# A change to a kernel

A Trainium2 kernel in raw Bass. Each change is traced through the code before it is run; then its result is given, and at the end why.

## The inputs

From the reference program:

~~~python
D_MODEL = 1024
BATCH = 1
SEQ = 256
DEPTH = 2
N_MIXERS = 4
ALPHA = (2 * DEPTH) ** 0.25
BETA = (8 * DEPTH) ** -0.25
LN_EPS = 1e-5
ML_HEADS = 4
ML_DV = D_MODEL // ML_HEADS
ML_DK = ML_DV // 2
ML_CHUNK = 64
ML_IN = 2 * ML_HEADS * ML_DK + 2 * D_MODEL + 4 * ML_HEADS
GLA_HEADS = 4
GLA_DK = D_MODEL // 2 // GLA_HEADS
GLA_DV = D_MODEL // GLA_HEADS
GLA_RANK = 16
GLA_TAU = 16.0
GLA_CHUNK = 32
GLA_IN = 2 * GLA_HEADS * GLA_DK + 2 * D_MODEL + 2 * GLA_RANK
LRU_WIDTH = D_MODEL
LRU_BLOCKS = 4
LRU_BW = LRU_WIDTH // LRU_BLOCKS
CONV_WIDTH = 4
LRU_C = 8.0
LRU_IN = 2 * LRU_WIDTH
MLA_HEADS = 8
MLA_NOPE = 128
MLA_ROPE = 64
MLA_DV = 128
MLA_Q_RANK = 384
MLA_KV_RANK = 256
MLA_IN = MLA_Q_RANK + MLA_KV_RANK + MLA_ROPE
ROPE_THETA = 10000.0
Q_BLOCK = 128
N_EXPERTS = 16
EXPERT_FF = 1024
CAPACITY_FACTOR = 2
N_MLSTM = (DEPTH - 0 + N_MIXERS - 1) // N_MIXERS
N_GLA = (DEPTH - 1 + N_MIXERS - 1) // N_MIXERS
N_LRU = (DEPTH - 2 + N_MIXERS - 1) // N_MIXERS
HEAD_DIM = 64
def setup_inputs(seed=0):
    out = dict(first_inputs(seed))
    for name, value in second_inputs(seed + 1).items():
        if name != "x":
            out[name + "_2"] = value
    for name, value in third_inputs(seed + 2).items():
        if name != "x":
            out[name + "_3"] = value
    return out
def setup_inputs(seed=0):
    import zlib
    import numpy as np
    out = dict(_drawn_inputs(seed))
    spreads = {}
    factors = {'mlstm_norm_g': 3.41,
     'gla_norm_g': 3.893,
     'l0_norm_g_2': 4.005,
     'l0_nsa_gate_b_2': 5.298,
     'l0_cmp_pe_k_2': 8.0,
     'mem_norm_g_2': 8.0,
     'pool_scale_3': 2.822,
     'c_w_in_3': 5.794,
     'c_w_out_3': 5.714,
     'rel_bias_3': 8.0,
     'final_norm_3': 2.789}
    for name, (base, spread) in spreads.items():
        noise = np.random.default_rng([zlib.crc32(name.encode()), seed]).standard_normal(out[name].shape)
        drawn = base * np.exp(spread * noise) if base else spread * noise
        out[name] = jnp.asarray(drawn.astype(out[name].dtype))
    for name, factor in factors.items():
        out[name] = (out[name] * factor).astype(out[name].dtype)
    return out
~~~

## The kernel

This version passes the check below. Parts that the changes do not touch are left out, as marked.

~~~python
import math
from contextlib import ExitStack, contextmanager
import numpy as np
import concourse.bass as bass
from concourse import mybir
F32 = mybir.dt.float32
F32R = mybir.dt.float32r
I32 = mybir.dt.int32
ALU = mybir.AluOpType
ACT = mybir.ActivationFunctionType
AX = mybir.AxisListType.X
P = 128
T = 256
TT = T // P
# ... lines 15 to 20 left out
RING = 9
HIGHS = 2 * (SLOTS - RING)
# ... lines 23 to 28 stand in the diff
EXTRA = (6, 7, 8)
SPLIT, SPLITS = 4, 13
# ... lines 31 to 33 left out
E, CAP, FF = 16, 2 * T // 16, 1024
QUADS = E * CAP // P
EQ = P // CAP
HD = 64
# ... lines 38 to 46 left out
    at, cols = {}, 0
# ... lines 48 to 51 left out
        at[name] = (cols, n)
# ... lines 53 to 55 left out
    at, cols = const_layout()
# ... lines 57 to 94 left out
class Machine:
    def __init__(self, nc, ctx, consts):
# ... lines 97 to 105 left out
        at, self.at = nc.sbuf_base - 4 * total, {}
# ... lines 107 to 124 left out
        self.ps = ctx.enter_context(nc.psum_tensor("accumulators", [P, 8, BANK], F32))
# ... lines 126 to 143 left out
        self.units, self.pieces = [], []
# ... lines 145 to 164 left out
    def const(self, name, shape=None, rows=P):
        a, n = self.layout[name]
        v = self.cst[0:rows, a:a + n]
        return v
# ... lines 169 to 171 left out
        after = self.free_at[slot]
        self.loads[slot] += 16 * len(parts)
        pieces = []
        at = 0
# ... lines 176 to 198 left out
        after = [free(k) for k in (slot, slot + 1)]
# ... lines 200 to 205 left out
        first, end = stream.ends(u)
        self.use_count = max(self.use_count, end)
        for k, at in ((slot, first), (slot + 1, end)):
# ... lines 209 to 242 left out
    def lows(self, dve, end):
        while self.lows_made < min(end, len(self.pieces)):
            p = self.pieces[self.lows_made]
            dve.wait_ge(self.high_ready, p.n + 1)
            dve.tensor_tensor(p.low(), p.raw(), p.high().bitcast(F32), ALU.subtract).then_inc(self.low_ready, 1)
            self.lows_made += 1
# ... lines 249 to 295 left out
        entries, before = self.entries, self.stages - 1
# ... lines 297 to 329 left out
    def __init__(self, n, stream, unit, start, size, buffer, after):
        self.n, self.stream, self.unit, self.start, self.size, self.buffer, self.after = n, stream, unit, start, size, buffer, after
# ... lines 332 to 340 left out
    def __init__(self, m, units, sizes=(), pairs=0, extra=()):
        self.pairs, self.extra = pairs, extra
        self.m, self.parts, self.n, self.begin = m, units, len(units), m.use_count
        self.slots, self.full, self.end, self.pieces = [], [], [], []
        for u, parts in enumerate(units):
            if u in extra:
                slot, full, end, pieces = m.add_extra(self, u)
            elif u < pairs:
                slot, full, end, pieces = m.add_pair(self, u)
            else:
                slot, full, end, pieces = m.add_unit(self, u, parts, sizes[u] if sizes else ())
            self.slots.append(slot)
            self.full.append(full)
            self.end.append(end)
            self.pieces.append(pieces)
        m.queue.append(self)
# ... lines 357 to 401 left out
        units, sizes, self.first, self.per, self.step, self.widths = [], [], [], [], [], []
# ... lines 403 to 424 left out
    def chunk(self, u, c):
        p, width = self.at(u, c), self.widths[u]
        a = c % self.step[u] * width
        return p.high()[:, a:a + width], p.low()[:, a:a + width]
# ... lines 429 to 438 left out
    units = [[(lambda slot: slot.rearrange("p (c n) -> p c n", c=2), wv[:, c:c + 2, :])] for c in range(0, rows // P, 2)]
# ... lines 440 to 442 left out
    units = [[(lambda slot: slot, w[q, a, e])] for q in range(QUADS) for w in ws for a in range(DC // 4) for e in range(EQ)][:-EQ]
    rows = wd.rearrange("(q e) (p c) n -> q c e p n", e=EQ, p=P)[QUADS - 1]
# ... lines 445 to 451 left out
    units = [[(lambda slot: slot.rearrange("p (c n) -> p c n", c=DC), w[:, :, u * T:(u + 1) * T])] for u in range(D_FF // T) for w in ws]
# ... lines 453 to 460 left out
    def link(ins):
        done[0] += 1
        ins.then_inc(sem, 1)
        eng.wait_ge(sem, done[0])
    return link
def bview(ap, axis, n):
    u = ap.unsqueeze(axis)
    shape = list(u.shape)
    shape[axis] = n
    return u.to_broadcast(shape)
class RmsTail:
    def __init__(self, m, scratch, gain=None, final=None, rows=None, out=None, eps=1e-6):
        self.m, self.gain, self.final, self.rows, self.out, self.eps = m, gain, final, rows, out, eps
        self.diagonal = [scratch[:, t * P:(t + 1) * P] for t in range(TT)]
        self.sums = m.small[:, 0:8].rearrange("p (r t h) -> p r t h", r=2, t=TT)
        self.rstd = m.small[:, 8:12].rearrange("p (r t) -> p r t", r=2)
        self.warm = m.small[:, 12:13]
        self.together = 4
# ... lines 479 to 534 left out
        ahead = 0
# ... lines 536 to 553 left out
        link = chain(dve, s["steps"])
# ... lines 555 to 604 left out
    def __init__(self, m, scratch, gain, final=None, rows=None, eps=1e-6):
        super().__init__(m, scratch, gain, final, rows, None, eps)
        self.factor, self.halved = m.small[:, 40:42], m.small[:, 42:44]
        self.rows_of = m.work[:, 2048:2304]
    def pair(self, c):
        bank = ((4, 5, 6, 7) if self.bank == 4 else (4, 5, 2, 3))[c // 2]
# ... lines 611 to 674 left out
        link = chain(dve, s["steps"])
# ... lines 676 to 699 left out
        sums = self.sums[:, 0 if self.final is None else 1]
# ... lines 701 to 718 left out
    def __init__(self, m, layer, i, norm, into, scratch=None, eps=1e-5):
        self.m, self.norm, self.into, self.scratch, self.eps = m, norm, into, scratch, eps
        self.rows = m.norm_rows[i]
# ... lines 722 to 846 left out
        link = chain(dve, s["router_steps"])
        sums = m.ps[:, 4, 0:2 * E]
# ... lines 849 to 954 left out
    def __init__(self, m, stream, chunks, lhs, tail, bank=0, hidden=None):
        self.m, self.stream, self.chunks, self.lhs, self.tail, self.bank, self.hidden = m, stream, chunks, lhs, tail, bank, hidden
        tail.bank = (bank + 4) % 8
# ... lines 958 to 967 left out
    def chunk(self, pe, i, order=(0, 1), before=None):
        self.begin(pe, i)
        for t in order:
            if before:
                before(i, t)
            for h in range(2):
                last = self.product(pe, i, t, h)
        last.then_inc(self.m.used, 1)
# ... lines 976 to 992 left out
    def lows(self, dve, i):
        self.m.lows(dve, self.stream.piece(i))
# ... lines 995 to 998 left out
    def vector(self, dve, s, add=1.0):
# ... lines 1000 to 1002 left out
    def __init__(self, m, stream, chunks, lhs, tail):
        self.m, self.stream, self.chunks, self.tail = m, stream, chunks, tail
        self.names = ["out_" + n for n in tail.names]
        self.out = Out(m, stream, chunks, lhs, tail)
# ... lines 1007 to 1055 left out
MLSTM_UNITS = tuple(((c, n),) for c, n in ((3072, 16), (0, 512), (512, 512), (1024, 512), (1536, 512), (2048, 512), (2560, 512)))
def mlstm_gate_bias(m):
    return m.small[0:MLSTM_UNITS[0][0][1], 140:141]
def mlstm(m, in_stream, out_stream, tail):
    GATES, Q, K, V, O = 0, 1, 2, 3, 5
    H, ar, w = ML_HEADS, m.arena, m.work
# ... lines 1062 to 1071 left out
    rows = w[0:H, 4096:4096 + 4 * T].rearrange("p (d k t) -> p d k t", d=2, k=2)
# ... lines 1073 to 1082 left out
    scores = m.ps[:, 4, :].rearrange("p (i n) -> p i n", i=4)
# ... lines 1084 to 1091 left out
    def chunk(i):
        return [m.work_r[:, (2 * i + k) * T:(2 * i + k + 1) * T] for k in range(2)]
    proj = Projection(m, in_stream, ("gates", "turned", "turned", "head_rows", "head_rows", "row_sigmoid", "row_sigmoid"),
                      {GATES: (G, gb), Q: q, K: keys, V: v_parts[0], V + 1: v_parts[1], O: o[0], O + 1: o[1]})
    n, tiles = len(MLSTM_UNITS), -(-m.column_count // P)
# ... lines 1097 to 1110 left out
            def ahead(eng):
                eng.wait_ge(s["sums_ready"], 2 * H)
                experts.load_extra(eng, EXTRA[0])
                eng.wait_ge(s["gated"], H)
                experts.load_extra(eng, EXTRA[2])
# ... lines 1116 to 1286 left out
            def limit(h):
                dve.wait_ge(s["scored"], h + 1)
                if h > 1:
                    dve.wait_ge(s["sums_ready"], 2 * h - 2)
                for d in range(2):
                    dve.scalar_tensor_tensor(Wt[h % 2][:, d, 1 - d:3 - d, :], spread[:, d, :].rearrange("p (k n) -> p k n", k=2), -1.0, bview(masks[:, d, :], 1, 2),
                                             ALU.mult, ALU.add).then_inc(s["limited"], 1)
            def weigh(h):
                dve.wait_ge(s["exp_done"], 6 * h + 6)
                for d in range(2):
                    W = Wt[h % 2][:, d]
                    dve.scalar_tensor_tensor(W, scores[:, d:d + 3, :], ML_DK ** -0.5, W, ALU.mult, ALU.mult).then_inc(s["weights_made"], 1)
# ... lines 1299 to 1326 left out
                dve.tensor_tensor(h_acc[h], h_acc[h], o[h // 2][:, :, h % 2 * ML_DV:(h % 2 + 1) * ML_DV], ALU.mult).then_inc(s["gated"], 1)
# ... lines 1328 to 1399 left out
    ar = m.arena
# ... lines 1401 to 1424 left out
    sums = (2, 6)
# ... lines 1426 to 1718 left out
def gla(m, in_stream, out_stream, tail):
    LOW, Q, K, V, Z = 0, 1, 2, 3, 5
    H, DK, DV, R = 4, P, 2 * P, GLA_RANK
    ar, w = m.arena, m.work
# ... lines 1723 to 1732 left out
    neg = [m.small[:, 6 * h:6 * h + 6].rearrange("p (d i) -> p d i", d=2) for h in range(H)]
# ... lines 1734 to 1736 left out
    gain, bias = m.columns["gla_norm_g"], m.columns["gla_gate_b"]
# ... lines 1738 to 1746 left out
    def chunk(i):
        return [m.work_r[:, (2 * i + k) * T:(2 * i + k + 1) * T] for k in range(2)]
    out = m.ps[:, 7, :].rearrange("p (t n) -> p t n", t=TT)
    proj = Projection(m, in_stream, ("low_rank", "turned", "turned", "plain", "plain", "row_silu", "row_silu"),
                      {LOW: lowT, Q: q, K: keys, V: v[0], V + 1: v[1], Z: z[0], Z + 1: z[1]})
# ... lines 1752 to 1767 left out
            def ahead(eng):
                eng.wait_ge(s["out_ready"], H)
                eng.wait_ge(s["gated"], H)
                for u in (EXTRA[0], EXTRA[2]):
                    experts.load_extra(eng, u)
# ... lines 1773 to 1948 left out
            def weigh(h):
                dve.wait_ge(s["off_ready"], 2 * h + 2)
                if h > 1:
                    dve.wait_ge(s["out_ready"], h - 1)
                for d in range(2):
                    keep = m.const("keep_fwd" if d == 0 else "keep_bwd")
                    dve.scalar_tensor_tensor(Wf[h % 2][:, d, 0:2, :], scores(d)[:, 0:2, :], DK ** -0.5, bview(keep, 1, 2), ALU.mult, ALU.mult).then_inc(s["weights_ready"], 1)
                dve.wait_ge(s["weights_ready"], 3 * h + 2)
                dve.tensor_tensor(Wf[h % 2][:, 0, 0:2, :], Wf[h % 2][:, 0, 0:2, :], Wf[h % 2][:, 1, 0:2, :], ALU.add).then_inc(s["weights_ready"], 1)
# ... lines 1958 to 1972 left out
                dve.tensor_tensor(h_acc[h], h_acc[h], z[h // 2][:, :, h % 2 * DV:(h % 2 + 1) * DV], ALU.mult).then_inc(s["gated"], 1)
# ... lines 1974 to 2025 left out
    def __init__(self, m, a, rows, tiles):
        self.m, self.a, self.rows, self.tiles = m, a, rows, tiles
        w = m.work
        self.bias = m.small[0:32, 56:56 + HEADS]
        self.line, self.bucket = w[0:HEADS, 3328:3840], w[0:32, 3840:4096]
        self.mem = m.arena[:, 5120:7168].rearrange("p (t n) -> p t n", t=TT)
        self.pieces = m.arena[:, 5120:7168].rearrange("p (k c n) -> p k c n", k=2, c=2)
        self.weights = [a[k].rearrange("(c p) n -> p c n", p=P) for k in ("l1_w_mem_kv_2", "l0_w_mem_kv_2")]
        self.late, self.early = w[:, 1024:2048], w[:, 5120:6144]
        self.kept = m.arena[:, 12288:13312]
        self.sin, self.cos, self.k, self.pos = (w[:, x:y] for x, y in ((0, 512), (512, 1024), (1024, 1536), (1536, 1792)))
        self.pos_i = m.place("positions", [P, T], I32, m.at["work"] + 4 * 2048)
        self.attn = [m.arena[:, 11520 + T * i:11520 + T * (i + 1)] for i in range(2)]
        self.ret = [m.keep[:, T * i:T * (i + 1)] for i in range(2)]
        self.ss = m.small[:, 54:56]
        self.gain = m.columns["mem_norm_g"]
# ... lines 2042 to 2132 left out
        link = chain(dve, s["angle_steps"])
# ... lines 2134 to 2146 left out
        freq, pos, sin, cos, k = self.m.const("freq"), self.pos, self.sin, self.cos, self.k
        link = chain(dve, s["angle_steps"], 1)
# ... lines 2149 to 2163 left out
class Projection:
# ... lines 2165 to 2167 left out
    def __init__(self, m, stream, kinds, places, cos=None, sin=None, tmp=None, half=()):
        self.m, self.stream, self.kinds, self.places = m, stream, kinds, places
        self.cos, self.sin, self.tmp, self.half = cos, sin, tmp, half
        self.scalar_count = [sum((k in self.SCALAR) + (k == "half_silu") for k in kinds[:u + 1]) for u in range(len(kinds))]
        self.vector_count = [sum(k in self.VECTOR for k in kinds[:u + 1]) for u in range(len(kinds))]
        self.swap_count = [sum(k == "swapped" for k in kinds[:u + 1]) for u in range(len(kinds))]
        self.rotated_count = [sum(k in ("swapped", "paired") for k in kinds[:u + 1]) for u in range(len(kinds))]
    def width(self, u):
        return self.stream.widths[u]
    def banks(self, u):
        return self.m.ps[:, 2 * (u % 2):2 * (u % 2) + 2, :]
# ... lines 2179 to 2182 left out
    def lows(self, dve, u, k):
        self.m.lows(dve, self.stream.at(u, 2 * k).n + 1 + LEAD)
    def quarter(self, pe, s, u, k):
# ... lines 2186 to 2190 left out
        for c in (2 * k, 2 * k + 1):
# ... lines 2192 to 2194 left out
            first, last_one = c == 0, c == DC - 1
# ... lines 2196 to 2222 left out
    def leave_scalar(self, act, s, u):
# ... lines 2224 to 2227 left out
        banks = self.banks(u)
# ... lines 2229 to 2237 left out
        elif kind == "index":
            act.copy(z[0], banks[:, 0, 0:T]).then_inc(s["scalar_freed"], 1)
        elif kind == "plain":
            act.copy(z[:, 0, :], banks[:, 0, 0:self.width(u)]).then_inc(s["scalar_freed"], 1)
        elif kind == "silu":
            act.activation(z.rearrange("p i t -> p (i t)"), flat, ACT.Silu).then_inc(s["scalar_freed"], 1)
        elif kind in ("row_silu", "row_sigmoid"):
            act.activation(z.rearrange("p t n -> p (t n)"), flat, ACT.Silu if kind == "row_silu" else ACT.Sigmoid).then_inc(s["scalar_freed"], 1)
# ... lines 2246 to 2251 stand in the diff
            self.stream.wait_done(dve, u)
            dve.tensor_copy(z[:, 1, :], banks[:, 1, 0:self.width(u)]).then_inc(s["vector_freed"], 1)
        elif kind == "scaled":
            self.stream.wait_done(dve, u)
            dve.tensor_tensor(z, banks.rearrange("p b (i t) -> p (b i) t", i=2), bview(self.cos, 1, 4), ALU.mult).then_inc(s["vector_freed"], 1)
        elif kind == "gates":
            self.stream.wait_done(dve, u)
            dve.tensor_scalar(z[0], banks[0:self.width(u), 0, 0:T], z[1], None, ALU.add).then_inc(s["vector_freed"], 1)
        elif kind == "head_rows":
            self.stream.wait_done(dve, u)
            dve.tensor_copy(z[:, 1], banks[:, 1, :].rearrange("p (h n) -> p h n", h=2)).then_inc(s["vector_freed"], 1)
        elif kind == "index":
            self.stream.wait_done(dve, u)
# ... lines 2265 to 2279 stand in the diff
            za, zb = (z[:, i:4:2, :] for i in range(2))
            ta, tb = self.tmp[:, 0:2, :], self.tmp[:, 2:4, :]
            c, sn = bview(self.cos, 1, 2), bview(self.sin, 1, 2)
# ... lines 2283 to 2286 left out
            dve.sem_inc(s["vector_freed"], 1)
            link(dve.tensor_tensor(za, za, tb, ALU.subtract))
            link(dve.tensor_tensor(zb, zb, ta, ALU.add))
            dve.sem_inc(s["rotated"], 1)
class Pair:
    def __init__(self, q, k, v, rows, gate, high, low, causal=True, out=((6, 384), (7, 384)), own=None, compressed=None):
        self.q, self.k, self.v, self.rows, self.gate, self.high, self.low = q, k, v, rows, gate, high, low
        self.causal, self.out, self.own, self.compressed = causal, out, own, compressed
    def parts(self, t):
        return range(t + 1) if self.causal else range(TT)
    def at(self, t, k):
        return (0, 1, 2)[t + k] if self.causal else 2 * t + k
    def span(self, t):
        return (slice(0, P) if t == 0 else slice(P, 3 * P)) if self.causal else slice(t * T, (t + 1) * T)
# ... lines 2301 to 2307 stand in the diff
        self.flat, self.ct = compressed_scores, compressed_turned
# ... lines 2309 to 2321 stand in the diff
            for b in range(2):
                n = len(u.parts(t)) * P
                last = pe.matmul(m.ps[:, 4 + b, u.span(t)], u.q[b][:, t * P:(t + 1) * P], u.k[b][:, 0:n], start=True, stop=True)
        if u.compressed:
            for t in range(TT):
                last = pe.matmul(m.ps[:, 4, 3 * P + t * NCMP:3 * P + (t + 1) * NCMP], u.q[0][:, t * P:(t + 1) * P], u.compressed[0],
                                 start=True, stop=True)
# ... lines 2329 to 2370 stand in the diff
        dve.wait_ge(s["exp_out"], self.exps[i + 1])
        first = 0 if u.compressed else 2
        link(dve.reciprocal(sums[:, first:6], sums[:, first:6]))
        if u.compressed:
            by = sums.rearrange("p (b t) -> p b t", b=3)
            link(dve.tensor_tensor(by, by, u.own, ALU.mult))
        for b in range(2):
            for t in range(TT):
                x = self.L[p][:, b, u.span(t)]
                j = 2 + 2 * b + t
                dve.tensor_scalar(x, x, sums[:, j:j + 1], None, ALU.mult).then_inc(s["weights"], 1)
        if u.compressed:
            dve.tensor_tensor(self.cs[p], self.cs[p], bview(sums[:, 0:2], 2, NCMP), ALU.mult).then_inc(s["weights"], 1)
        else:
            dve.sem_inc(s["weights"], 1)
# ... lines 2386 to 2397 stand in the diff
        m, u = self.m, self.units[i]
        n = u.length()
        dve.wait_ge(s["weights_turned"], i + 1)
# ... lines 2401 to 2403 left out
        dve.sem_inc(s["vector_turned"], 1)
    def move_scalar(self, act, s, i):
        n = self.units[i].length()
        act.wait_ge(s["weights_turned"], i + 1)
        act.copy(self.PT[:, 1, 0:n], self.m.ps[:, 7, 0:n]).then_inc(s["scalar_turned"], 1)
    def answer(self, pe, s, i):
# ... lines 2410 to 2415 stand in the diff
            for k in u.parts(t):
# ... lines 2417 to 2426 left out
        rows = self.out_rows(u)
        (bank, col), (other, _) = u.out
# ... lines 2429 to 2437 left out
        dve.tensor_tensor(g, self.sums_out(u), g, ALU.mult).then_inc(s["gated"], 1)
# ... lines 2439 to 2462 left out
def even_layer(m, in_stream, out_stream, a, kvm, cos, sin, tiles_stored):
    NK, NQ, NV, NZ, MK, MQ, MV, MZ, EQ_EZ = range(9)
# ... lines 2465 to 2468 left out
    places = {u: zT[:, i] for u, i in home.items()}
    mv = places[MV] = ar[:, 7168:8192].rearrange("p (t n) -> p t n", t=TT)
    nv = places[NV] = ar[:, 8192:8752].rearrange("p (t n) -> p t n", t=TT)
    proj = Projection(m, in_stream, ("swapped", "swapped", "plain", "silu", "swapped", "swapped", "plain", "silu", "half_silu"), places,
                      cos=cos, sin=sin, tmp=m.cst[:, 512:1024].rearrange("p (i t) -> p i t", i=2), half=((NK, 0),))
# ... lines 2474 to 2510 left out
    with m.stage("even", *proj.names, *heads.names, *tail.names, "pe_turned", "pe_moved", "hidden", "constant_ready", "hidden_ready", "made", "keys_ready",
# ... lines 2512 to 2524 left out
        def _(pe):
# ... lines 2526 to 2543 left out
            def between(u, k):
# ... lines 2545 to 2560 left out
                if u >= first:
# ... lines 2562 to 2567 left out
                    else:
                        if i == 0:
                            pe.wait_ge(s["vector_freed"], proj.vector_count[NV])
                        if i == 8:
                            pe.wait_ge(s["vector_freed"], proj.vector_count[MV])
                        heads.answer(pe, s, i)
            for u in range(n):
# ... lines 2575 to 2584 stand in the diff
                chunk(2 * (i - early))
                heads.turn(pe, s, i)
                chunk(2 * (i - early) + 1)
# ... lines 2588 to 2634 left out
        def _(dve):
# ... lines 2636 to 2642 stand in the diff
                    dve.tensor_copy(constant, m.ps[:, 7, 32:33]).then_inc(s["constant_ready"], 1)
                    dve.wait_ge(s["scalar_freed"], proj.scalar_count[NV])
                    dve.wait_ge(s["vector_freed"], proj.vector_count[NV])
                    dve.wait_ge(m.compressor_loaded, 112)
                    dve.tensor_tensor(gates, gates, bview(gate_bias, 1, TT), ALU.add).then_inc(s["biased"], 1)
# ... lines 2648 to 2662 left out
                if u >= first:
                    i = 2 * (u - first) + k // 2
                    if k % 2 == 0:
# ... lines 2666 to 2680 stand in the diff
                out.lows(dve, 6 + 2 * (i - early))
                if i + 1 < apart:
                    heads.limit(dve, s, i + 1, link)
# ... lines 2684 to 2700 left out
def odd_layer(m, in_stream, out_stream, a, kvm, cos, sin):
    H = RET_HEADS
    ar, w = m.arena, m.work
    RQ, RK, RV, RZ, EQ_EZ = (0, 7), (1, 8), (2, 3, 9, 10), (4, 5, 11, 12), 6
    at = {0: 0, 1: 1024, 7: 2048, 8: 3072, 6: 4096, 2: 5120, 3: 6144, 9: 7168, 10: 8192, 4: 9216, 5: 10240, 11: 11264, 12: 12288}
    n = len(ODD_UNITS)
    kinds = ["paired", "paired", "plain", "plain", "row_silu", "row_silu", "half_silu", "paired", "paired", "plain", "plain", "row_silu", "row_silu"]
# ... lines 2708 to 2711 left out
    places = {u: rows(u) if k in ("plain", "row_silu") else blocks(u) for u, k in enumerate(kinds)}
# ... lines 2713 to 2728 left out
    with m.stage("odd", *proj.names, *heads.names, *("out_" + n for n in tail.names), "decay_loaded", "ret_scores", "decayed", "out_ready", "var_ready", "std_ready", "shift_ready",
# ... lines 2730 to 2741 left out
        def _(pe):
            def score(h):
# ... lines 2744 to 3012 left out
def pool_conv(m, in_stream, out_stream, a, tail):
    C, B, S, J = 4, 4, 4, 8
    GATE, VALUE, POOLED = 0, 1, 2
    PAD = CONV_K - 1
    OFF = 16
# ... lines 3018 to 3051 left out
    with m.stage("pool_conv", *proj.names, *("out_" + n for n in tail.names), "spread", "spread_moved", "pool_w_loaded", "conv_w_loaded", "cw_copied", "cw_spread",
# ... lines 3053 to 3104 left out
            def chunk(i):
                if i < C:
                    pe.wait_ge(s["pool_low"], i + 1)
                else:
                    pe.wait_ge(s["conv_low"], i - C + 1)
                out.chunk(pe, i)
# ... lines 3111 to 3174 left out
        def _(dve):
            link = chain(dve, s["steps"])
            def gated(half):
# ... lines 3178 to 3199 left out
            for g in range(C):
                sums = lv[g + 1][:, 0, OFF:]
# ... lines 3202 to 3226 left out
            dve.sem_inc(s["normed"], 1)
            out.lows(dve, DC)
            for c in range(C):
                dve.wait_ge(s["conv_high"], c + 1)
                dve.tensor_tensor(conv_low[:, c, :], yT[:, c, :], conv_high[:, c, :].bitcast(F32), ALU.subtract).then_inc(s["conv_low"], 1)
            out.vector(dve, own)
# ... lines 3233 to 3242 stand in the diff
        loaded = s["bias0_loaded"] if i % 2 == 0 else s["bias1_loaded"]
        for b in range(2):
            for t in range(TT):
                pool.dma_start(self.bias[i % 2][:, b, self.units[i].span(t)], self.tiles[2 * i + b, t, :, 0:(t + 1) * P]).then_inc(loaded, 16)
    def limit(self, dve, s, i, link):
        m, p = self.m, i % 2
        L, least = self.L[p], self.least[p]
        dve.wait_ge(s["scores"], i + 1)
        dve.wait_ge(s["bias0_loaded"] if p == 0 else s["bias1_loaded"], 64 * (i // 2 + 1))
        if i >= 2:
# ... lines 3253 to 3263 stand in the diff
        act.copy(u.high.rearrange("p (t n) -> p t n", t=TT), self.sums_out(u)).then_inc(s["high"], 1)
    def low(self, dve, s, i):
# ... lines 3266 to 3268 left out
        dve.tensor_tensor(low, self.sums_out(u), high.bitcast(F32), ALU.subtract).then_inc(s["gated"], 1)
C_UNITS = [[(3072, 512)], [(3584, 64), (3584, 64), (3648, 8)]] + [[(c, 512)] for c in (1024, 0, 2048, 1536, 512, 2560)]
def selected_attention(m, in_stream, out_stream, tiles, tail):
    QI, INDEX, K, Q, V = 0, 1, (2, 5), (3, 6), (4, 7)
    ar = m.arena
    n = len(C_UNITS)
    kinds = ["turned", "index", "turned", "turned", "plain", "turned", "turned", "plain"]
# ... lines 3276 to 3278 left out
    places = {u: ar[:, a:a + 1024].rearrange("p (t n) -> p t n", t=TT) if u in V else blocks(u) for u, a in home.items()}
# ... lines 3280 to 3286 stand in the diff
    units = []
    for c in range(HEADS // 2):
        h, i = c // 4, c % 4
        units.append(Pair([blocks(Q[h])[rows, i] for rows in both], [blocks(K[h])[rows, i] for rows in both],
                          lambda b, k, h=h, i=i: places[V[h]][:, k, (2 * i + b) * HD:(2 * i + b + 1) * HD], both, None,
# ... lines 3292 to 3298 stand in the diff
    out = Out(m, out_stream, len(units), lambda c, t: [x[:, t * P:(t + 1) * P] for x in (units[c].high, units[c].low)], tail)
    early = 4
    with m.stage("selected", *proj.names, *heads.names, *("out_" + n for n in tail.names), "index_scores", "relu_out", "index_steps", "index_used", "chosen", joined=True) as (block, s):
# ... lines 3302 to 3314 left out
        def _(pe):
# ... lines 3316 to 3323 left out
            def between(u, k):
# ... lines 3325 to 3330 left out
                if (u, k) == (4, 3):
# ... lines 3332 to 3340 stand in the diff
                    else:
                        if i == 0:
                            pe.wait_ge(s["scalar_freed"], proj.scalar_count[V[0]])
                            pe.wait_ge(s["vector_freed"], proj.vector_count[V[0]])
                        heads.answer(pe, s, i)
                if (u, k) == (7, 1):
                    pe.wait_ge(s["scalar_freed"], proj.scalar_count[Q[1]])
                    heads.score(pe, s, 4)
            for u in range(n):
# ... lines 3350 to 3364 stand in the diff
                if i < len(units) - 1:
                    chunk(2 * (i - early) + 1)
                heads.answer(pe, s, i)
            pe.wait_ge(s["gated"], len(units) - 1)
            out.finish(pe, own["answered"], lambda: pe.wait_ge(s["gated"], len(units)))
            tail.tensor(pe, own)
        @block.scalar
        def _(act):
# ... lines 3373 to 3377 left out
            def between(u, k):
# ... lines 3379 to 3381 left out
                if 0 <= at < 4:
                    relu(2 * at)
# ... lines 3384 to 3392 stand in the diff
                    else:
# ... lines 3394 to 3409 left out
        def _(dve):
            link = chain(dve, s["head_steps"])
            counts = chain(dve, s["index_steps"])
# ... lines 3413 to 3426 left out
            def between(u, k):
# ... lines 3428 to 3430 left out
                if (u, k) == (2, 1):
                    dve.wait_ge(s["vector_freed"], proj.vector_count[INDEX])
# ... lines 3433 to 3435 left out
                if (u, k) == (3, 1):
                    counts(dve.scalar_tensor_tensor(score, score, (IDX_HEADS * IDX_DIM) ** -0.5, m.const("neg_rows"), ALU.mult, ALU.add))
# ... lines 3438 to 3465 stand in the diff
                out.lows(dve, min(6 + 2 * (i - early), len(units)))
                if i + 1 < len(units):
                    heads.limit(dve, s, i + 1, link)
# ... lines 3469 to 3594 left out
def kernel(**inputs):
# ... lines 3596 to 3607 left out
    consts = nc.dram_tensor("constants_dram", table.shape, F32, kind="ExternalInput").ap()
# ... lines 3609 to 3614 left out
~~~

## The check

Each version is built for the chip and then run in the instruction-level simulator with its race detector on. The run must end, and the outputs must be finite and agree with the reference within bounds. A version can fail by a data race, a semaphore race, a deadlock, NaN or inf, wrong values, a read of memory that it has not written, or a refusal by the build. The simulator fills memory that was never written with NaN and refuses most reads of bytes that still belong to an earlier tile.

## Change 1, to the kernel above

~~~diff
--- before.py
+++ after.py
@@ -23,6 +23,7 @@
 LEAD = HIGHS - 1
 AHEAD = HIGHS - 2
 NEG = -1e30
+FAR = 3e38
 DEPTH = 2
 ALPHA = (2 * DEPTH) ** 0.25
 SET = 64
@@ -2246,6 +2247,18 @@
         else:
             act.copy(z[:, 0:2, :].rearrange("p i t -> p (i t)"), banks[:, 0, :]).then_inc(s["scalar_freed"], 1)
             act.activation(z[:, 2:4, :].rearrange("p i t -> p (i t)"), banks[:, 1, :], ACT.Silu).then_inc(s["scalar_freed"], 1)
+    def leave_swapped(self, dve, s, u, link, h):
+        z, banks = self.places[u], self.banks(u)
+        rows = slice(0, HD) if (u, h) in self.half else slice(None)
+        zz, turned, t = z[rows, 2 * h:2 * h + 2, :], banks[rows, h, :].rearrange("p (i t) -> p i t", i=2), self.tmp[rows, 0:2, :]
+        dve.wait_ge(s["swapped"], 2 * self.swap_count[u] - 1 + h)
+        link(dve.tensor_tensor(t, turned, bview(self.sin[rows], 1, 2), ALU.mult))
+        if h == 1:
+            dve.sem_inc(s["vector_freed"], 1)
+        link(dve.tensor_tensor(zz, zz, bview(self.cos[rows], 1, 2), ALU.mult))
+        link(dve.tensor_tensor(zz, zz, t, ALU.add))
+        if h == 1:
+            dve.sem_inc(s["rotated"], 1)
     def leave_vector(self, dve, s, u, link):
         kind, z, banks = self.kinds[u], self.places[u], self.banks(u)
         if kind == "plain":
@@ -2265,15 +2278,7 @@
             dve.tensor_copy(z[1], banks[:, 1, :].rearrange("p (t n) -> p t n", t=TT)[:, :, 0:IDX_HEADS]).then_inc(s["vector_freed"], 1)
         elif kind == "swapped":
             for h in range(2):
-                rows = slice(0, HD) if (u, h) in self.half else slice(None)
-                zz, turned, t = z[rows, 2 * h:2 * h + 2, :], banks[rows, h, :].rearrange("p (i t) -> p i t", i=2), self.tmp[rows, 0:2, :]
-                dve.wait_ge(s["swapped"], 2 * self.swap_count[u] - 1 + h)
-                link(dve.tensor_tensor(t, turned, bview(self.sin[rows], 1, 2), ALU.mult))
-                if h == 1:
-                    dve.sem_inc(s["vector_freed"], 1)
-                link(dve.tensor_tensor(zz, zz, bview(self.cos[rows], 1, 2), ALU.mult))
-                link(dve.tensor_tensor(zz, zz, t, ALU.add))
-            dve.sem_inc(s["rotated"], 1)
+                self.leave_swapped(dve, s, u, link, h)
         elif kind == "paired":
             self.stream.wait_done(dve, u)
             a, b = (banks[:, :, i * T:(i + 1) * T] for i in range(2))
@@ -2301,7 +2306,7 @@
     def length(self):
         return 3 * P if self.causal else 2 * T
 class Heads:
-    names = ("scores", "masked", "limits", "exp_out", "weights", "weights_turned", "vector_turned", "scalar_turned", "summed", "gated",
+    names = ("scores", "limits", "exp_out", "weights", "weights_turned", "vector_turned", "scalar_turned", "summed", "gated",
              "high", "low", "head_steps")
     def __init__(self, m, units, L, PT, compressed_scores=None, compressed_turned=None, scale=HD ** -0.5):
         self.m, self.units, self.L, self.PT, self.scale = m, units, L, PT, scale
@@ -2309,13 +2314,19 @@
         self.cs = [x.rearrange("p (t s) -> p t s", t=TT)[:, :, 0:NCMP] for x in compressed_scores or ()]
         self.least = [m.small[:, 24 * p:24 * p + 6] for p in range(2)]
         self.sums = [m.small[:, 24 * p + 6:24 * p + 12] for p in range(2)]
-        self.exps = [0]
+        self.exps, self.limited = [0], [0]
         for u in units:
             self.exps.append(self.exps[-1] + (6 if u.compressed else 4))
+            self.limited.append(self.limited[-1] + (5 if u.compressed else 4 if u.causal else 1))
+    def scores_read(self, pe, s, i):
+        if self.units[i].causal:
+            pe.wait_ge(s["limits"], self.limited[i + 1])
+        else:
+            pe.wait_ge(s["exp_out"], self.exps[i + 1])
     def score(self, pe, s, i):
         m, u = self.m, self.units[i]
         if i > 0:
-            pe.wait_ge(s["masked"], i)
+            self.scores_read(pe, s, i - 1)
             if self.units[i - 1].out[0][0] == 4:
                 pe.wait_ge(s["gated"], i)
         for t in range(TT):
@@ -2329,42 +2340,47 @@
         last.then_inc(s["scores"], 1)
     def limit(self, dve, s, i, link):
         m, u, p = self.m, self.units[i], i % 2
-        n = u.length()
-        L, least = self.L[p][:, :, 0:n], self.least[p]
+        L, least = self.L[p], self.least[p]
         dve.wait_ge(s["scores"], i + 1)
         if i >= 2:
             dve.wait_ge(s["weights_turned"], i - 1)
-        if u.causal:
-            link(dve.scalar_tensor_tensor(L, m.ps[:, 4:6, 0:n], -self.scale, bview(m.const("neg_rows"), 1, 2), ALU.mult, ALU.subtract))
-        else:
-            link(dve.tensor_scalar(L, m.ps[:, 4:6, 0:n], -self.scale, None, ALU.mult))
+        if not u.causal:
+            link(dve.tensor_reduce(least[:, 2:6], m.ps[:, 4:6, :].rearrange("p b (t s) -> p (b t) s", t=TT), AX, ALU.max))
+            dve.tensor_scalar(least[:, 2:6], least[:, 2:6], -self.scale, None, ALU.mult).then_inc(s["limits"], 1)
+            return
         if u.compressed:
             cs = self.cs[p]
             link(dve.scalar_tensor_tensor(cs, m.ps[:, 4, 3 * P:3 * P + 2 * NCMP].rearrange("p (t s) -> p t s", t=TT), -self.scale,
                                           m.const("neg_cmp").rearrange("p (t s) -> p t s", t=TT), ALU.mult, ALU.subtract))
-        dve.sem_inc(s["masked"], 1)
-        lb = least[:, 2:6].rearrange("p (b t) -> p b t", b=2)
-        if u.causal:
-            link(dve.tensor_reduce(lb[:, :, 0], L[:, :, 0:P], AX, ALU.min))
-            link(dve.tensor_reduce(lb[:, :, 1], L[:, :, P:3 * P], AX, ALU.min))
-        else:
-            link(dve.tensor_reduce(least[:, 2:6], L.rearrange("p b (t s) -> p (b t) s", t=TT), AX, ALU.min))
-        if u.compressed:
-            link(dve.tensor_reduce(least[:, 0:2], cs, AX, ALU.min))
-        dve.sem_inc(s["limits"], 1)
+            dve.tensor_reduce(least[:, 0:2], cs, AX, ALU.min).then_inc(s["limits"], 1)
+        for b in range(2):
+            for t in range(TT):
+                j = 2 + 2 * b + t
+                dve.tensor_tensor_reduce(L[:, b, u.span(t)], m.ps[:, 4 + b, u.span(t)], m.const("neg_rows")[:, u.span(t)], -self.scale, FAR,
+                                         ALU.add, ALU.min, least[:, j:j + 1]).then_inc(s["limits"], 1)
     def exponentials(self, act, s, i):
         u, p = self.units[i], i % 2
         least, sums = self.least[p], self.sums[p]
-        act.wait_ge(s["limits"], i + 1)
+        limited = self.limited[i]
+        if u.compressed:
+            limited += 1
+            act.wait_ge(s["limits"], limited)
+            for t in range(TT):
+                x = self.cs[p][:, t, :]
+                act.activation(x, x, ACT.Exp, bias=least[:, t:t + 1], scale=-1.0, accum_out=sums[:, t:t + 1]).then_inc(s["exp_out"], 1)
+        if not u.causal:
+            act.wait_ge(s["limits"], limited + 1)
         for b in range(2):
             for t in range(TT):
                 j = 2 + 2 * b + t
                 x = self.L[p][:, b, u.span(t)]
-                act.activation(x, x, ACT.Exp, bias=least[:, j:j + 1], scale=-1.0, accum_out=sums[:, j:j + 1]).then_inc(s["exp_out"], 1)
-        if u.compressed:
-            for t in range(TT):
-                x = self.cs[p][:, t, :]
-                act.activation(x, x, ACT.Exp, bias=least[:, t:t + 1], scale=-1.0, accum_out=sums[:, t:t + 1]).then_inc(s["exp_out"], 1)
+                if u.causal:
+                    limited += 1
+                    act.wait_ge(s["limits"], limited)
+                    act.activation(x, x, ACT.Exp, bias=least[:, j:j + 1], scale=-1.0, accum_out=sums[:, j:j + 1]).then_inc(s["exp_out"], 1)
+                else:
+                    act.activation(x, self.m.ps[:, 4 + b, u.span(t)], ACT.Exp, bias=least[:, j:j + 1], scale=self.scale,
+                                   accum_out=sums[:, j:j + 1]).then_inc(s["exp_out"], 1)
     def weigh(self, dve, s, i, link):
         u, p = self.units[i], i % 2
         sums = self.sums[p]
@@ -2386,12 +2402,13 @@
     def turn(self, pe, s, i):
         m, u, p = self.m, self.units[i], i % 2
         ident = m.const("ident")
-        pe.wait_ge(s["weights"], 5 * i + 5)
-        pe.wait_ge(s["gated"], i)
         for b in range(2):
+            pe.wait_ge(s["weights"], 5 * i + 2 * b + 2)
             for a in range(u.length() // P):
                 last = pe.transpose(m.ps[:, 6 + b, a * P:(a + 1) * P], self.L[p][:, b, a * P:(a + 1) * P], ident)
         if u.compressed:
+            pe.wait_ge(s["weights"], 5 * i + 5)
+            pe.wait_ge(s["gated"], i)
             last = pe.transpose(m.ps[0:32 + NCMP, 6, 3 * P:4 * P], self.flat[p][:, 0:32 + NCMP], ident)
         last.then_inc(s["weights_turned"], 1)
     def move_vector(self, dve, s, i, link):
@@ -2410,6 +2427,8 @@
         m, u = self.m, self.units[i]
         pe.wait_ge(s["vector_turned"], i + 1)
         pe.wait_ge(s["scalar_turned"], i + 1)
+        if i > 0:
+            pe.wait_ge(s["gated"], i)
         joined = u.rows[0] == u.rows[1]
         for t in range(TT):
             bank, col = u.out[t]
@@ -2575,10 +2594,12 @@
                 for k in range(4):
                     proj.quarter(pe, s, u, k)
                     between(u, k)
+            def banks_free(c, t):
+                if (c, t) == (0, 0):
+                    pe.wait_ge(s["scalar_freed"], proj.scalar_count[EQ_EZ])
             def chunk(c):
                 pe.wait_ge(s["low"], of_chunk(c))
-                out.chunk(pe, c)
-            pe.wait_ge(s["scalar_freed"], proj.scalar_count[EQ_EZ])
+                out.chunk(pe, c, (1, 0) if c == 0 else (0, 1), banks_free)
             for i in range(early, apart):
                 if i + 1 < apart:
                     heads.score(pe, s, i + 1)
@@ -2636,7 +2657,12 @@
             rotary = chain(dve, s["rotary_steps"])
             link = chain(dve, s["head_steps"])
             def between(u, k):
-                if u > 0 and k == (1 if proj.kinds[u - 1] == "swapped" else 0):
+                if u > 0 and proj.kinds[u - 1] == "swapped":
+                    if u < first and k == 1:
+                        proj.leave_vector(dve, s, u - 1, rotary)
+                    if u >= first and k == 1:
+                        proj.leave_swapped(dve, s, u - 1, rotary, 0)
+                elif u > 0 and k == 0:
                     proj.leave_vector(dve, s, u - 1, rotary)
                 if u == 3 and k == 0:
                     dve.wait_ge(s["hidden"], 1)
@@ -2666,15 +2692,18 @@
                         heads.limit(dve, s, i + 1, link)
                         heads.move_vector(dve, s, i, link)
                     else:
-                        heads.weigh(dve, s, i + 1, link)
                         if i == 0:
                             dve.wait_ge(s["scalar_freed"], proj.scalar_count[NZ])
                         if i == 8:
                             dve.wait_ge(s["scalar_freed"], proj.scalar_count[MZ])
                         heads.gate(dve, s, i)
                         heads.low(dve, s, i)
+                    if k == 2 and proj.kinds[u - 1] == "swapped":
+                        proj.leave_swapped(dve, s, u - 1, rotary, 1)
             for u in range(n):
                 for k in range(4):
+                    if u >= first and k % 2 == 1:
+                        heads.weigh(dve, s, 2 * (u - first) + k // 2 + 1, link)
                     proj.lows(dve, u, k)
                     between(u, k)
             for i in range(early, apart):
@@ -3233,10 +3262,10 @@
 HEADS = 16
 IDX_HEADS, IDX_DIM = 8, 64
 class SelectedHeads(Heads):
-    names = Heads.names + ("bias0_loaded", "bias1_loaded")
-    def __init__(self, m, units, L, PT, bias, neg, tiles):
+    names = Heads.names + ("masked", "bias0_loaded", "bias1_loaded")
+    def __init__(self, m, units, L, PT, bias, left_out, tiles):
         super().__init__(m, units, L, PT)
-        self.bias, self.neg, self.tiles = bias, neg, tiles
+        self.bias, self.left_out, self.tiles = bias, left_out, tiles
     def load(self, pool, s, i):
         if i >= 2:
             pool.wait_ge(s["masked"], i - 1)
@@ -3253,11 +3282,13 @@
             dve.wait_ge(s["weights_turned"], i - 1)
         link(dve.scalar_tensor_tensor(L, m.ps[:, 4:6, 0:3 * P], -self.scale, self.bias[p], ALU.mult, ALU.subtract))
         dve.sem_inc(s["masked"], 1)
-        link(dve.tensor_tensor(L, L, bview(self.neg, 1, 2), ALU.subtract))
-        lb = least[:, 2:6].rearrange("p (b t) -> p b t", b=2)
-        link(dve.tensor_reduce(lb[:, :, 0], L[:, :, 0:P], AX, ALU.min))
-        link(dve.tensor_reduce(lb[:, :, 1], L[:, :, P:3 * P], AX, ALU.min))
-        dve.sem_inc(s["limits"], 1)
+        for b in range(2):
+            for t in range(TT):
+                j, x = 2 + 2 * b + t, L[:, b, self.units[i].span(t)]
+                dve.tensor_tensor_reduce(x, x, self.left_out[:, self.units[i].span(t)], 1.0, FAR, ALU.add, ALU.min,
+                                         least[:, j:j + 1]).then_inc(s["limits"], 1)
+    def scores_read(self, pe, s, i):
+        pe.wait_ge(s["masked"], i + 1)
     def high(self, act, s, i):
         u = self.units[i]
         act.wait_ge(s["summed"], i + 1)
@@ -3280,7 +3311,7 @@
     keys, weights = ar[:, 7168:7424], ar[:, 7424:7440].rearrange("p (t n) -> p t n", t=TT)
     places[INDEX] = keys, weights
     proj = Projection(m, in_stream, kinds, places)
-    score, neg = ar[:, 12048:12432], ar[:, 11664:12048]
+    score, left_out = ar[:, 12048:12432], ar[:, 11664:12048]
     relus = [ar[:, 12432 + 384 * r:12816 + 384 * r] for r in range(2)]
     top = m.small[:, 60:76].rearrange("p (t k) -> p t k", t=TT)
     both = [slice(0, HD), slice(HD, P)]
@@ -3292,7 +3323,7 @@
                           blocks(Q[h], m.arena_r)[:, i], blocks(K[h], m.arena_r)[:, i]))
     heads = SelectedHeads(m, units, [ar[:, 7440 + 768 * p:8208 + 768 * p].rearrange("p (b n) -> p b n", b=2) for p in range(2)],
                           ar[:, 8976:9744].rearrange("p (b n) -> p b n", b=2),
-                          [ar[:, 9744 + 768 * p:10512 + 768 * p].rearrange("p (b n) -> p b n", b=2) for p in range(2)], neg, tiles)
+                          [ar[:, 9744 + 768 * p:10512 + 768 * p].rearrange("p (b n) -> p b n", b=2) for p in range(2)], left_out, tiles)
     spans = (slice(0, P), slice(P, 3 * P))
     STRUCK = -3e38
     first = 5
@@ -3332,9 +3363,10 @@
                     pe.wait_ge(s["relu_out"], IDX_HEADS)
                     pe.wait_ge(s["scalar_freed"], proj.scalar_count[Q[0]])
                     heads.score(pe, s, 0)
-                if u in (5, 6):
-                    i = 2 * (u - first) + k // 2
-                    if k % 2 == 0:
+                at = 4 * (u - first) + k - 1
+                if 0 <= at < 8:
+                    i = at // 2
+                    if at % 2 == 0:
                         if i < 3:
                             heads.score(pe, s, i + 1)
                         heads.turn(pe, s, i)
@@ -3350,15 +3382,16 @@
                 for k in range(4):
                     proj.quarter(pe, s, u, k)
                     between(u, k)
+            def banks_free(c, t):
+                if (c, t) == (0, 1):
+                    pe.wait_ge(s["scalar_freed"], proj.scalar_count[V[1]])
+                    pe.wait_ge(s["vector_freed"], proj.vector_count[V[1]])
             def chunk(c):
                 pe.wait_ge(s["gated"], c + 1)
-                out.chunk(pe, c)
+                out.chunk(pe, c, (0, 1), banks_free)
             for i in range(early, len(units)):
                 if i + 1 < len(units):
                     heads.score(pe, s, i + 1)
-                if i == early:
-                    pe.wait_ge(s["scalar_freed"], proj.scalar_count[V[1]])
-                    pe.wait_ge(s["vector_freed"], proj.vector_count[V[1]])
                 if i < len(units) - 1:
                     chunk(2 * (i - early))
                 heads.turn(pe, s, i)
@@ -3384,9 +3417,10 @@
                     relu(2 * at + 1)
                 if (u, k) == (4, 3):
                     heads.exponentials(act, s, 0)
-                if u in (5, 6):
-                    i = 2 * (u - first) + k // 2
-                    if k % 2 == 0:
+                at = 4 * (u - first) + k - 1
+                if 0 <= at < 8:
+                    i = at // 2
+                    if at % 2 == 0:
                         heads.move_scalar(act, s, i)
                         if i < 3:
                             heads.exponentials(act, s, i + 1)
@@ -3438,28 +3472,34 @@
                 if 4 * u + k in range(13, 17):
                     choose(TOPK // 8 // 4)
                 if (u, k) == (4, 1):
-                    counts(dve.tensor_scalar(neg, score, STRUCK / 2, NEG, ALU.is_gt, ALU.mult))
-                    counts(dve.tensor_tensor(neg, neg, m.const("neg_rows"), ALU.add))
-                if (u, k) == (4, 3):
-                    heads.limit(dve, s, 0, link)
-                    heads.weigh(dve, s, 0, link)
-                if u in (5, 6):
-                    i = 2 * (u - first) + k // 2
-                    if k % 2 == 0:
+                    counts(dve.tensor_scalar(left_out, score, STRUCK / 2, -NEG, ALU.is_gt, ALU.mult))
+                    counts(dve.tensor_tensor(left_out, left_out, m.const("neg_rows"), ALU.subtract))
+                at = 4 * (u - first) + k - 1
+                if 0 <= at < 8:
+                    i = at // 2
+                    if at % 2 == 0:
                         if i < 3:
                             heads.limit(dve, s, i + 1, link)
                         heads.move_vector(dve, s, i, link)
                     else:
-                        if i < 3:
-                            heads.weigh(dve, s, i + 1, link)
                         heads.low(dve, s, i)
                 if (u, k) == (7, 1):
                     heads.limit(dve, s, 4, link)
+            def ahead(u, k):
+                at = 4 * (u - first) + k - 1
+                if (u, k) == (4, 3):
+                    heads.limit(dve, s, 0, link)
+                if at == -1:
+                    heads.weigh(dve, s, 0, link)
+                if at in (1, 3, 5):
+                    heads.weigh(dve, s, at // 2 + 1, link)
                 if (u, k) == (7, 2):
                     heads.weigh(dve, s, 4, link)
             for u in range(n):
                 for k in range(4):
-                    proj.lows(dve, u, k)
+                    ahead(u, k)
+                    if (u, k) != (4, 2):
+                        proj.lows(dve, u, k)
                     between(u, k)
             proj.leave_vector(dve, s, n - 1, None)
             for i in range(early, len(units)):
~~~

### Trace

1. The diff in order.
   - `FAR = 3e38` is added.
   - `leave_swapped` splits the swapped evacuation per half `h`.
   - "masked" moves from `Heads.names` to `SelectedHeads.names`.
   - `limited` counts 5, 4 or 1 per unit, and `scores_read` replaces the wait on "masked".
   - `limit` uses `tensor_tensor_reduce` out of banks 4 and 5. Non-causal units only reduce there.
   - `exponentials` handles the compressed part first and waits per block. For non-causal units it reads PSUM.
   - `turn` waits per half of "weights", and its "gated" wait now stands only under `u.compressed`. `answer` gains `wait_ge(s["gated"], i)`.
   - `even_layer` changes `banks_free`, the chunk order, the place of `weigh` and the swapped halves.
   - `SelectedHeads` fuses mask and minimum and renames `neg` to `left_out` with the sign turned.
   - `selected_attention` shifts head steps by one quarter, adds `ahead`, skips one `lows` and adds `banks_free`.

2. Is the sign of the mask kept? The old code gave ps * -scale - neg_rows, so -1e30 became +1e30. The new operands are ps, `neg_rows`, `-self.scale`, `ALU.add`, `ALU.min`. If the factor applies after the add, a masked element becomes about +1e30 * scale, which the minimum ignores and exp(-x + least) turns into 0. The selected call has factor 1.0 and `left_out` = +1e30 for an unchosen element, minus `neg_rows`, again large and positive. Both calls agree with that order. Two struck terms give 2e30, far below `FAR`. Each call has one PSUM tensor at most, which VectorE may read. The Trainium skill does not say how the builder orders the factor.

3. Do the "limits" counts match? A compressed unit has one cs reduction and four blocks, 5. A causal unit has 4. A non-causal unit has one, on its `tensor_scalar`, while the preceding reduce is linked. ACT waits `limited + 1`, then one more for each block. Selected units leave `causal` at True, so 4 each, with four `then_inc(s["limits"], 1)`. All increments come from one queue in order. The minimum of block (b, t) is written by the same instruction that releases ACT, and later blocks touch other columns of L and `least`.

4. Are L and `least` reused early? For i >= 2 `limit` waits `weights_turned >= i - 1`, so turn(i-2) and with it exp(i-2) and weigh(i-2) are over. ACT's non-causal write to L follows "limits", which follows that wait. That ordering holds.

5. Non-causal exponentials read banks 4 and 5 on ACT. Could `answer(i)` with output in bank 4 overwrite scores of i+1? `score(i+1)` waits gated >= i+1 when unit i's output is in bank 4, so scores cannot be ahead of that answer. The next score waits `exp_out >= exps[i+1]`. Closed by `if self.units[i - 1].out[0][0] == 4`. The odd layer's use of the class is left out.

6. "weights" rises by four blocks and a fifth. turn(0) waits 2, then 4; turn(1) waits 7, then 9. The blocks are weighed in b order, so each half is complete when it is transposed. The compressed transpose waits 5i+5.

7. Even layer, swapped halves: MK and MQ leave half 0 at k = 1 and half 1 at k = 2, with `vector_freed` and `rotated` only at h = 1. The order on `tmp` is kept by `rotary`. The move at k = 2 follows `move_vector`, which needs turn(i) of the same quarter and not the freed bank. No cycle appears in the printed lines.

8. Out banks in the even layer: chunk 0 takes t = 1 first. If t = 1 means banks 2 and 3, their last user is unit 7 (MZ), left by ACT. At i = 8 DVE waits `proj.scalar_count[MZ]` before gate(8), and answer(9) waits gated >= 9 before the chunks. Unit 8's banks 0 and 1 are covered by `banks_free` at (0, 0). In the selected layer t = 0 needs unit 6, whose kind "turned" has no branch in `leave_vector`, and PE waited `proj.scalar_count[Q[1]]` at (7, 1). Unit 7 is covered at (0, 1).

9. Selected layer, quarter (4, 3): DVE skips `lows` at (4, 2) and then waits for scores(0), which PE issues after quarter (4, 3). The call at (4, 1) made lows up to at(4, 2).n + 1 + LEAD. With two chunks a piece, quarter 3 needs index at(4, 2).n + 2, so LEAD >= 2 suffices. SLOTS is left out, so this stays open, though a LEAD of 1 would be a very short pipeline.

10. Now the wait removed from `turn`. Outputs of unit i are by default at `(6, 384), (7, 384)`; ordinary transposes of a causal unit i+1 go to `m.ps[:, 6 + b, a * P:...]`, columns 0 to 383 of the same banks, on all partitions. There the columns are disjoint but the bank and quadrants are the same. What else orders turn(i+1) after the read of output i?
    - Selected, i = 0: DVE at (5, 2) runs `ahead`, at = 1, weigh(1), bringing "weights" to 10. Only then come `proj.lows` and `heads.low(0)`, which reads `sums_out` from banks 6 and 7 and raises "gated". ACT's `high(0)` reads them after "summed".
    - PE does answer(0) at (5, 2), quarter (5, 3), score(2) waiting masked >= 2 (set by limit(1) at at = 0), then turn(1) waiting weights >= 7 and 9. All these were raised before low(0).
    - The new `gated >= 1` stands in answer(1), behind turn(1).

11. Could the quarter's own low pieces imply low(0)? `lows` runs LEAD pieces ahead, and those for (5, 3) were made before low(0). The ring does not supply the edge.

12. The even layer repeats it: `heads.weigh` of i+1 stands before `heads.gate(i)` in the DVE stream, score(i+2) needs only limits of i+1, and turn(i+1) writes bank 6 while gate(i) may read it. A compressed unit's "gated" wait comes after its six ordinary transposes, so it guards only columns 384 and up.

13. The Trainium skill's PSUM page states that a TensorE write and a VectorE or ScalarE read in one bank and quadrant collide even at disjoint columns, and asks for guarding by bank. The matmuls of a quarter give time but no order.

14. Weighing: values, counts and buffer reuse hold. The skipped `lows` is open only through an unseen constant. The dropped `gated` wait leaves an unordered same-bank pair on every early pair of units. For a causal unit i+1 it involves no common bytes, so the doubt is whether the checker holds to bank granularity. The forecast is a PSUM bank conflict between turn(i+1) and the evacuation of output i.

Verdict before the run: it fails with a data race (chance of passing: 45 in 100).

### Result

The version failed with a data race.

~~~text
PsumBankConflict: PSUM bank conflict (core 0): PE WRITE(accumulators) and the earlier DVE READ(accumulators) both use PSUM bank 6, partitions 0-31, and nothing orders them: the earlier instruction is DVE instruction #643 and engine PE is only synchronized with DVE instructions through #638.
Prior Instruction I-8380 : DVE TensorTensor wait:S[set1_13]>=1 out=[dt.float32@arena_52_set+2048:[[13312, 64], [1, 256]]] in=[dt.float32@accumulators_set+3456:[[4096, 64], [512, 2], [1, 128]], dt.float32@arena_52_set+2048:[[13312, 64], [1, 256]]] op=AluOpType.mult  update:S[set1_14]++1
Current Instruction I-6974 :  PE Matmult wait:S[set1_9]>=7 out=[dt.float32@accumulators_set+3072:[[4096, 128], [1, 128]]] in=[dt.float32@constants_60_set:[[2211, 128], [1, 128]], dt.float32@arena_52_set+9776:[[13312, 128], [1, 128]]] start_tensor_calc=True stop_tensor_calc=True is_transpose=True tile_size=(128, 128) tile_position=(0, 0) 
~~~

## Trying a fix

Steps 10, 12 and 13 found it. `weights >= 7` marks `turn(1)`, writing bank 6 from column 0 (3072 = 6 * 512). Instruction I-8380 is `gate(0)`, reading column 384 of banks 6 and 7. The "gated" wait must precede both halves' transposes, for every kind of unit.

~~~diff
--- before.py
+++ after.py
@@ -2403,4 +2403,5 @@
         m, u, p = self.m, self.units[i], i % 2
         ident = m.const("ident")
+        pe.wait_ge(s["gated"], i)
         for b in range(2):
             pe.wait_ge(s["weights"], 5 * i + 2 * b + 2)
@@ -2409,5 +2410,4 @@
         if u.compressed:
             pe.wait_ge(s["weights"], 5 * i + 5)
-            pe.wait_ge(s["gated"], i)
             last = pe.transpose(m.ps[0:32 + NCMP, 6, 3 * P:4 * P], self.flat[p][:, 0:32 + NCMP], ident)
         last.then_inc(s["weights_turned"], 1)
~~~

The wait puts `turn(i)` behind the evacuation of output i-1 in both layers, and the separate waits on "weights" stay. `gate(i-1)` or `low(i-1)` needs only `answer(i-1)`, which PE issues earlier, so no cycle appears in the printed lines. The remaining doubt is a second fault behind the first: the skipped `lows` at (4, 2), the banks of the first output chunk, or the fused reduction. Chance of passing: 77 in 100.

The patched version failed with a semaphore race.

~~~text
SemaphoreRace: PE (I-7799) waits for semaphore $173 set1_9 >= 67, which can be met by DVE (I-8772) (incremented it to 66), DVE (I-8773) (incremented it to 67) and also by DVE (I-8772) (incremented it to 66), DVE (I-8776) (incremented it to 70): on hardware the wait may pass after either.
~~~

### A second try, on top of the first

The bank conflict no longer shows; a count race is now reported. 67 = 5 * 13 + 2, the wait of `turn(13)` for half 0. `weigh` raises "weights" on four `tensor_scalar` instructions, to 66, 67, 68 and 69, and for an uncompressed unit ends with a bare `dve.sem_inc`, to 70: by that count I-8776. No wait orders that `sem_inc` behind the four, so 65 plus block 0 and the `sem_inc` can pass 67 while block 1 is unfinished. The old wait, `5 * i + 5`, counted all five; the change's `5 * i + 2 * b + 2` exposed it. The `sem_inc` must follow the increments that the wait counts. A DVE wait for `5 * i + 4` before it does so and keeps the halves. `SelectedHeads` inherits `weigh`, so it is mended too; the changed "vector_freed", "rotated" and "masked" increments stand behind `link`.

~~~diff
--- before.py
+++ after.py
@@ -2399,4 +2399,5 @@
             dve.tensor_tensor(self.cs[p], self.cs[p], bview(sums[:, 0:2], 2, NCMP), ALU.mult).then_inc(s["weights"], 1)
         else:
+            dve.wait_ge(s["weights"], 5 * i + 4)
             dve.sem_inc(s["weights"], 1)
     def turn(self, pe, s, i):
~~~

Earlier units leave "weights" at `5 * i`, so `5 * i + 4` counts exactly the four blocks, all issued before it on DVE: it cannot deadlock. The fifth increment then comes after every increment that either half's wait in `turn` counts, which removes the second way to reach 67. Totals stay at five for each unit. What weighs against it is another fault behind this one, likely in the skipped `lows` or in a part left out. Chance of passing: 80 in 100.

The patched version passed the check.

The pass confirms that the conflict and the count race are gone in the simulator; the patched version was not run on a chip. The patch cures both. It gives up the overlap of the ordinary transposes of `turn(i)` with the evacuation of output i-1, and DVE now waits at the end of each uncompressed `weigh`. The "gated" wait in `answer` repeats the one in `turn` and could go. The passing run tests both waits together, not the second alone. The first try said too little with "needs only `answer(i-1)`": `gate(0)` and `gate(8)` also wait for "scalar_freed", and in the early quarters `gate(i-1)` or `low(i-1)` stands behind `weigh(i)` on DVE, which needs `score(i)`. PE issues `score(i)` before `turn(i)`, so this closes no cycle, and the patched version ended.

## Why change 1 failed

Two rules decide the case. The Trainium skill's PSUM page says that a TensorE write and a VectorE or ScalarE read in one bank and quadrant collide even at disjoint columns. The original kernel also put weigh(i+1) before gate(i). There `pe.wait_ge(s["gated"], i)` ahead of the loop protected the banks; the failing version kept it only under `u.compressed`, and the new one in `answer` comes after the transposes too.

The second rule is about counts. An increment that a wait for at least a count leaves out is safe when it is ordered after the wait or after the increments that the wait counted. The bare `sem_inc` was ordered after neither. The same page says that a sequencer's increment can fire while earlier engine instructions are in flight. Before the change the wait counted all five, so none was left to stand in.

A chip would be exposed to the collision whenever the two accesses overlap in time, with an error status and mostly wrong reads; not run.

The trace in hindsight. Step 10 decided it: the "gated" wait is gone from before the transposes, and "weights" reaches 7 and 9 earlier in the DVE stream than the read. It worked this out for the selected layer, with `low(0)` and `high(0)` as readers. The first message shows a multiplying gate, so the reported pair is the one that step 12 gives, with i = 0. The selected layer's pair was never reported.

Step 6, and with it the claim in step 14 that the counts hold, is not sound for units without `compressed`. It took the fifth count as one more increment in order and did not ask whether a bare `sem_inc` waits for the blocks before it. The first message did not report this; the run after the first patch did.

Steps 2, 8 and 9 rested on unprinted lines: the operand order, the banks of the output chunks and LEAD. The patched version keeps those changes, and its pass settles them for the simulator. Step 11, also built on left-out lines, is borne out for the gate by the first message.

To carry over. When a wait is moved behind part of the PE writes it used to precede, list every VectorE or ScalarE read or write of the same PSUM bank and quadrant, at any column, and check that something else still orders it against those writes. When a wait for a full count is split into waits for partial counts, check that every increment left out is ordered after the ones counted or after the wait.
